# A change to a kernel

A Trainium2 kernel in raw Bass. Each change is traced through the code before it is run; then its result is given, and at the end why.

## The inputs

From the reference program:

~~~python
D_MODEL = 1024
BATCH = 1
SEQ = 512
DEPTH = 1
DEC_BATCH = 8
DEC_SEQ = 4
PAST_LEN = 256
PAGE_SIZE = 128
RET_HEADS = 4
RET_DK = 128
RET_DV = 128
RET_WIDTH = RET_HEADS * RET_DV
RET_CHUNK = 128
MOBA_HEADS = 8
MOBA_DH = 64
MOBA_WIDTH = MOBA_HEADS * MOBA_DH
MOBA_BLOCK = 256
MOBA_TOPK = 3
MOBA_QBLOCK = 128
N_GROUPS = 4
EXPERTS_PER_GROUP = 8
N_EXPERTS = N_GROUPS * EXPERTS_PER_GROUP
EXPERT_TOPK = 2
EXPERT_HIDDEN = 128
ALPHA = (2 * DEPTH) ** 0.25
BETA = (8 * DEPTH) ** -0.25
LN_EPS = 1e-5
W_IN = 4 * RET_WIDTH + 3 * MOBA_WIDTH + 2 * D_MODEL
kernel_name = "hybrid_retention_moba_hmoe_step"
F32 = jnp.float32
~~~

The reference program's inputs, by name, type and shape:

~~~text
x_prompt: float32 [1, 512, 1024]
x_sample: float32 [8, 4, 1024]
cache_k: float32 [1, 20, 128, 8, 64]
cache_v: float32 [1, 20, 128, 8, 64]
state_ret: float32 [1, 8, 4, 128, 128]
page_table: int32 [8, 2]
w_in: float32 [1, 1024, 5632]
b_merge: float32 [1, 2048]
gn_g: float32 [1, 512]
w_br_ret: float32 [1, 512, 1024]
w_br_moba: float32 [1, 512, 1024]
w_out: float32 [1, 1024, 1024]
ln1_g: float32 [1, 1024]
ln1_b: float32 [1, 1024]
w_router_group: float32 [1, 1024, 4]
b_router_group: float32 [1, 4]
w_router_expert: float32 [1, 4, 1024, 8]
b_router_expert: float32 [1, 4, 8]
w_exp_gate: float32 [1, 32, 1024, 128]
w_exp_up: float32 [1, 32, 1024, 128]
w_exp_down: float32 [1, 32, 128, 1024]
ln2_g: float32 [1, 1024]
ln2_b: float32 [1, 1024]
~~~

## The kernel

This version passes the check below. Parts that the changes do not touch are left out, as marked.

~~~python
from contextlib import ExitStack
import numpy as np
import concourse.bass as bass
from concourse import mybir
F32 = mybir.dt.float32
F32R = mybir.dt.float32r
I32 = mybir.dt.int32
U32 = mybir.dt.uint32
ALU = mybir.AluOpType
ACT = mybir.ActivationFunctionType
AX = mybir.AxisListType.X
P = 128
D = 1024
KD = D // P
NP, NS = 512, 32
T = NP + NS
HALF = T // 2
# ... lines 18 to 21 left out
RH, MH, DH = 4, 8, 64
G = 512
NE, NG, EPG = 32, 4, 8
CAP = 64
PAIRS = NE // 2
SLOTS = 11
# ... lines 28 to 44 left out
CO = {}
_o = 0
for _n, _w in _CW:
    CO[_n] = (_o, _w)
# ... lines 49 to 96 left out
        self.eng, self.sem, self.n = eng, sem, 0
# ... lines 98 to 105 left out
def hybrid_step(nc, xT_d, x_d, w_tiles, w_out_d, w_router, b_router, b_merge, gn_g, ln1_g, ln1_b, ln2_g, ln2_b,
# ... lines 107 to 109 left out
    with ExitStack() as ctx:
        def sb(name, shape, dt=F32):
            return ctx.enter_context(nc.sbuf_tensor(name, shape, dt))
        def sem(name):
            return ctx.enter_context(nc.semaphore(name))
        OM, TM = 0, 2560
        XT = TM + 5 * 2560
        FM = XT + KD * T
# ... lines 118 to 122 left out
        def under(pad, tensors):
            with ExitStack() as here:
                if pad:
                    here.enter_context(nc.sbuf_tensor(f"pad_{tensors[0][0]}", [P, pad], F32))
                return [here.enter_context(nc.sbuf_tensor(n, shape, F32R)) for n, shape in tensors]
        w_hi1, w_lo1 = under(0, [("w_hi1", [P, D]), ("w_lo1", [P, D])])
        o_r, = under(FM, [("o_parts", [P, 16, T])])
        M_LO, R_LO, M_HI, R_HI = 0, 4, 8, 12
        m_lo, = under(XT, [("merged_lo", [P, KD, T])])
        wo_early, = under(WO, [("w_out_early", [P, 5, 2, D])])
        arena = sb("arena", [P, ARENA])
        def tile3(base, a, b, rows=P):
            return arena[0:rows, base:base + a * b].rearrange("p (a b) -> p a b", a=a)
# ... lines 136 to 140 left out
        x_tm = tile3(0, TT, D)
        def expert(s):
            if s >= 8:
                return (cst[:, P:P + EW], scratch[:, 2048:2048 + EW],
# ... lines 145 to 147 left out
        xa_hi, xa_lo = under(0, [("xa_hi", [P, KD, T]), ("xa_lo", [P, KD, T])])
        wo_late, m_hi = under(0, [("w_out_late", [P, 3, 2, D]), ("merged_hi", [P, 2, KD, P])])
        work = sb("work", [P, 2 * KD * T])
        def wo_part(k, lo):
            return wo_early[:, k, lo, :] if k < 5 else wo_late[:, k - 5, lo, :]
        def wo_raw(k):
            return arena[:, WO + (2 * k + 1) * D:WO + (2 * k + 2) * D] if k < 5 else work[:, (2 * k - 9) * D:(2 * k - 8) * D]
        merged = tile3(XT, KD, T)
        kv_s = tile3(XT, 4, 1024)
        rst = arena[:, XT + 4096:XT + 4352].rearrange("p (u v) -> p u v", u=2)
# ... lines 158 to 162 left out
        picked = arena[:, RING:RING + 2 * TT * D].rearrange("p (t c n) -> p t c n", t=TT, c=2)
        dg = work[:, 0:1024].rearrange("p (c t n) -> p c t n", c=2, t=4)
        dgs = work[0:NS, 8192:8192 + 2 * NS].rearrange("p (c n) -> p c n", c=2)
# ... lines 166 to 177 stand in the diff
        sd = scratch[:, 2560:3840]
        qbd = scratch[:, 3840:4864].rearrange("p (c q) -> p c q", c=4)
        qds = scratch[:, 4864:4992].rearrange("p (h q) -> p h q", h=RH)
        sds = scratch[:, 4992:5120].rearrange("p (h q) -> p h q", h=RH)
# ... lines 182 to 187 left out
        kd4, rv4, rg4, xs = (arena[:, spare + n * P:spare + (n + 1) * P] for n in range(4))
        pt_n = tile3(spare + 512, 3, P)
        oTs = tile3(spare + 896, 4, NS)
# ... lines 191 to 198 stand in the diff
        logs = scratch[:, 2048:2048 + TT * 36].rearrange("p (t n) -> p t n", t=TT)
        rtr = scratch[:, 2304:5120]
        oh_lo = work[:, 0:2 * TT * P].rearrange("p (n q) -> p n q", n=2 * TT)
# ... lines 202 to 220 left out
        ps = ctx.enter_context(nc.psum_tensor("ps", [P, 8, 512], F32))
        def C(name, rows=P):
            o, w = CO[name]
            return cst[0:rows, o:o + w]
# ... lines 225 to 230 left out
        s_cst = sem("constants_loaded")
        s_pt = sem("page_table_loaded")
        s_kp = sem("key_pages_loaded")
        s_vp = sem("value_pages_loaded")
        s_mv = sem("sample_rows_moved")
        s_idle = sem("idle_written")
        s_rst = sem("head_state_stored")
        s_st = sem("states_loaded")
        s_sto = sem("states_stored")
        s_proj = sem("proj_done")
        s_pev = sem("proj_evacuated")
        s_tr = sem("group_transposed")
        s_trd = sem("token_major_written")
# ... lines 244 to 257 left out
        s_spl = sem("gate_and_branch_weights_split")
        s_tile = sem("gate_and_branch_tiles_done")
# ... lines 260 to 263 left out
        s_s = sem("scores_ready")
        s_su = sem("scores_used")
# ... lines 266 to 269 left out
        s_o = sem("products_ready")
# ... lines 271 to 276 left out
        s_cgs = sem("gates_ready")
        s_cb = sem("branches_done")
        s_cbu = sem("branches_used")
        s_mg = sem("merged_ready")
# ... lines 281 to 305 left out
        s_e = [sem(f"expert_gate_up_loaded{s}") for s in range(SLOTS)]
        s_ed = [sem(f"expert_down_loaded{s}") for s in range(SLOTS)]
# ... lines 308 to 337 left out
        lohi = sb("lohi", [P, 2, 2, TT], I32)
        def moba(p):
# ... lines 340 to 361 stand in the diff
            return {jb: n for n, jb in enumerate([jb for k, jb in ORDER if k == kind])}
        S_IDX, T_IDX, O_IDX = places("S"), places("T"), places("O")
        nS, nT, nO = len(S_IDX), len(T_IDX), len(O_IDX)
        EXP_IDX = {jb: n for n, jb in enumerate([jb for k, jb in ORDER if k == "S" and jb[0] in ("moba", "samp")])}
        def used(jb):
            return S_IDX[jb] + 1
        def turns_done(jb):
            return T_IDX[jb] + 1
        def done(*jb):
            return O_IDX[jb] + 1
        def logit(u, qb):
            return lg_m[:, u, L_OFF[qb]:L_OFF[qb] + P * (qb + 1)]
        def probs_t(u, kb):
# ... lines 375 to 382 stand in the diff
            return 6 + O_IDX[jb] % 2
        TILES = [("a", 0), ("b", 0), ("a", 1), ("b", 1)]
        for _n in range(KD):
# ... lines 386 to 391 stand in the diff
        def pair_slots(n):
            return 2 * n % SLOTS, (2 * n + 1) % SLOTS
        def wd(s, half):
            return expert(s)[:, 2 * D + half * 512:2 * D + (half + 1) * 512]
        @block.sync
        def _(sp):
# ... lines 398 to 444 left out
            def store_states(g):
                sp.wait_ge(s_su, used(("skv", g, 3)))
                sp.dma_start(sto[:, 4 * g:4 * g + 4], st.rearrange("k (b h) v -> k b h v", b=4)).then_inc(s_sto, 16)
            rpv = ret_prompt.rearrange("d b h k v -> (d b h) k v")
            def store_head(h):
                sp.wait_ge(s_ou, done("rets", h))
                sp.dma_start(rpv[h], rst[:, h % 2]).then_inc(s_rst, 16)
            def load_tile(m):
                kind, n = TILES[m]
                sp.dma_start(w_ring[:, m % 4, :], w_tile(TILE_AT[kind][n])).then_inc(s_w[m % 4], 16)
            sp.wait_ge(s_kst, 32)
            load_states(0)
# ... lines 457 to 464 left out
            sp.wait_ge(s_s, used(("samp", 0)))
# ... lines 466 to 471 left out
            sp.wait_ge(s_o, done("sampv", 0))
            key_pages(1)
            store_head(2)
            sp.wait_ge(s_s, used(("samp", 1)))
# ... lines 476 to 478 left out
            sp.wait_ge(s_su, used(("moba", 3, 1, 3)))
# ... lines 480 to 483 left out
            for m in range(4, 3 * KD):
                sp.wait_ge(s_spl, m - 3)
# ... lines 486 to 491 left out
            sp.wait_ge(s_tile, M_OF[("b", KD - 1)] + 1)
            for k in range(5, KD):
                load_wo(k)
            sp.wait_ge(s_tile, 3 * KD)
# ... lines 496 to 498 left out
            sp.wait_ge(s_mg, 10)
            sp.dma_start(ln_g, ln1_g.partition_broadcast(P)).then_inc(s_ln1, 16)
            sp.dma_start(ln_b, ln1_b.partition_broadcast(P)).then_inc(s_ln1, 16)
            GU = 2 * D
            def load_parts(s, rows):
                sp.dma_start(expert(s)[:, 0:GU], rows[:, 0:GU]).then_inc(s_e[s], 16)
                sp.dma_start(expert(s)[:, GU:EW], rows[:, GU:EW]).then_inc(s_ed[s], 16)
# ... lines 506 to 508 left out
            for t in range(TT):
                sp.wait_ge(s_x1, t + 1)
                rows = P if t < 4 else NS
                sp.dma_start(x1_d[t * P:t * P + rows], x_tm[0:rows, t, :]).then_inc(s_x1s, 16)
# ... lines 513 to 517 left out
            sp.wait_ge(s_nov, 1)
            sp.wait_ge(s_idx, 1)
            for s in (0, 1):
# ... lines 521 to 533 stand in the diff
            refill_down(10)
            sp.wait_ge(s_nov, 1)
            nov = sp.value_load(ev_i[0:1, 2 * OVP:2 * OVP + 1], min_val=0, max_val=OVP)
# ... lines 537 to 551 left out
                sp.wait_ge(s_fin, t + 1)
                sp.dma_start(y_prompt[0, t * P:(t + 1) * P, :], x_tm[:, t, :]).then_inc(s_out, 16)
            sp.wait_ge(s_finl, 1)
            sp.dma_start(y_sample.rearrange("b l n -> (b l) n"), x_tm[0:NS, 4, :]).then_inc(s_out, 16)
            sp.wait_ge(s_sto, 32)
            sp.wait_ge(s_x1s, 16 * TT)
            sp.wait_ge(s_rst, 64)
            sp.wait_ge(s_out, 16 * (2 + TT))
        @block.tensor
        def _(pe):
            mm = nc.tensor.matmul
            def tr(out, in_, rows):
                return nc.tensor.transpose(out, in_, ident[0:rows, 0:rows])
            def split_products(out, b, k_w, x_hi, x_lo, k_x, cols, start, stop):
                w = slice(k_w * P, (k_w + 1) * P)
                mm(out, w_hi[b][:, w], x_hi[:, k_x, cols], start=start, stop=False)
                mm(out, w_hi[b][:, w], x_lo[:, k_x, cols], start=False, stop=False)
                return mm(out, w_lo[b][:, w], x_hi[:, k_x, cols], start=False, stop=stop)
            def project_pieces(b, bank):
                n = KD // XQ
                for q in range(XQ):
                    pe.wait_ge(s_xs, q + 1)
                    for half in range(2):
                        for k in range(q * n, (q + 1) * n):
                            m = split_products(ps[:, bank + half, 0:HALF], b, k, xa_hi, xa_lo, k,
                                               slice(half * HALF, (half + 1) * HALF), k == 0, k == KD - 1)
                return m
            def project_split(b, bank, half, x_hi, x_lo):
                for k in range(KD):
                    m = split_products(ps[:, bank, 0:HALF], b, k, x_hi, x_lo, k,
                                       slice(half * HALF, (half + 1) * HALF), k == 0, k == KD - 1)
                return m
            pe.sem_inc(s_tr, 2)
            pe.sem_inc(s_gu, 1)
            def group(i, token_major):
                for j in range(4):
# ... lines 588 to 592 left out
                    else:
                        project_split(j % 2, 2 * (j % 2), 0, xa_hi, xa_lo)
                        project_split(j % 2, 2 * (j % 2) + 1, 1, xa_hi, xa_lo).then_inc(s_proj, 1)
# ... lines 596 to 613 left out
            pe.wait_ge(s_trd, 22)
            pe.wait_ge(s_fmc, 10)
            pe.wait_ge(s_cst, 16)
# ... lines 617 to 623 stand in the diff
                        m = mm(ps[0:NS, b, h * NS:(h + 1) * NS], fm[:, 4 * FM_OF[RK] + h, NP:T],
                               fm[:, 4 * FM_OF[RQ] + h, NP:T], start=True, stop=True)
                elif jb[0] == "moba":
                    _, p, u, qb = jb
                    rows = slice(u * DH, (u + 1) * DH)
                    m = mm(ps[:, b, 0:P * (qb + 1)], fm[rows, 4 * FM_OF[MQ] + p, qb * P:(qb + 1) * P],
                           fm[rows, 4 * FM_OF[MK] + p, 0:P * (qb + 1)], start=True, stop=True)
                elif jb[0] == "ret":
                    _, h, kb = jb
                    m = mm(ps[:, b, 0:NP - kb * P], fm[:, 4 * FM_OF[RK] + h, kb * P:(kb + 1) * P],
                           fm[:, 4 * FM_OF[RQ] + h, kb * P:NP], start=True, stop=True)
                elif jb[0] == "samp":
# ... lines 636 to 639 left out
                    for c in range(4):
                        for s in range(4):
                            mm(ps[NS * s:NS * (s + 1), b, past], qbd[:, c, (4 * g + s) * NS:(4 * g + s + 1) * NS],
                               kv_s[:, s, c * PAST:(c + 1) * PAST], start=c == 0, stop=c == 3, skip_group_check=True)
                    for c in range(4):
                        m = mm(ps[:, b, new], qbd[:, c, 4 * g * NS:4 * (g + 1) * NS],
                               fm[:, 4 * FM_OF[MK] + c, NP:T], start=c == 0, stop=c == 3, skip_group_check=True)
                else:
                    _, g, h = jb
                    rows = slice(h * NS, (h + 1) * NS)
# ... lines 650 to 652 left out
                    m = mm(ps[:, b, :], kd4[rows, :], vm[rows, :, :].rearrange("p s v -> p (s v)"),
                           start=True, stop=True)
                m.then_inc(s_s, 1)
            def turns(jb):
# ... lines 657 to 660 left out
                if jb[0] == "moba":
                    _, p, u, kb = jb
# ... lines 663 to 666 left out
                else:
                    g = jb[1]
                    new, past = new_past(g)
                    pe.wait_ge(s_exp, EXP_IDX[("samp", g)] + 1)
# ... lines 671 to 674 left out
            def products(jb):
# ... lines 676 to 679 left out
                if jb[0] == "pv":
                    p = jb[1]
                    for kb in range(4):
                        pe.wait_ge(s_tu, turns_done(("moba", p, 1, kb)))
# ... lines 684 to 686 left out
                elif jb[0] == "reto":
                    h = jb[1]
                    pe.wait_ge(s_su, used(("ret", h, 3)))
                    for qb in range(4):
                        for kb in range(qb + 1):
                            o = KT_OFF[kb] + (qb - kb) * P
                            m = mm(ps[:, b, qb * P:(qb + 1) * P], sd[:, o:o + P], rv_t[:, kb, h * P:(h + 1) * P],
                                   start=kb == 0, stop=kb == qb)
                elif jb[0] == "rets":
                    h = jb[1]
                    pe.wait_ge(s_kdec, 1)
                    for kb in range(4):
                        m = mm(ps[:, b, 0:P], rk_t[:, kb, h * P:(h + 1) * P], rv_t[:, kb, h * P:(h + 1) * P],
                               start=kb == 0, stop=kb == 3)
                elif jb[0] == "cross":
                    g = jb[1]
                    if g == 0:
                        pe.wait_ge(s_su, used(("inner",)))
                        for h in range(RH):
                            mm(ps[h * NS:(h + 1) * NS, b, 0:P], sds[0:NS, h, :], rv_t[0:NS, 4, h * P:(h + 1) * P],
# ... lines 707 to 709 left out
                    for s in range(4):
                        for h in range(RH):
                            m = mm(ps[h * NS:(h + 1) * NS, b, 0:P], qm[:, s, h, :], st[:, 4 * s + h, :],
                                   start=g == 1 and s == 0, stop=s == 3, skip_group_check=True)
                elif jb[0] == "sampv":
                    g = jb[1]
                    pe.wait_ge(s_tu, turns_done(("samp", g)))
                    pe.wait_ge(s_vp, 128 * (g + 1))
                    for pg in range(NPG):
                        for s in range(4):
                            mm(ps[NS * s:NS * (s + 1), b, :], pt_n[:, pg, NS * s:NS * (s + 1)],
                               kv_s[:, s, pg * 512:(pg + 1) * 512], start=pg == 0, stop=False, skip_group_check=True)
                    m = mm(ps[:, b, :], pt_n[0:NS, 2, :], mv_t[0:NS, 4, :], start=False, stop=True, skip_group_check=True)
                else:
                    g = jb[1]
                    pe.wait_ge(s_ou, done("sampv", g))
                    for c in range(4):
                        m = mm(ps[:, b, c * 16:(c + 1) * 16], om_s[:, c * P:(c + 1) * P], C("fold"), start=True, stop=True)
                m.then_inc(s_o, 1)
# ... lines 729 to 741 stand in the diff
                elif kind == "T":
                    turns(jb)
                elif kind == "O":
                    products(jb)
                elif kind == "G":
# ... lines 747 to 760 left out
            def branches(m):
                n = TILES[m][1]
                pe.wait_ge(s_spl, m + 1)
# ... lines 764 to 767 left out
                for br_, (hi, lo) in enumerate(((R_HI, R_LO), (M_HI, M_LO))):
                    for half in range(2):
                        cols = slice(half * HALF, (half + 1) * HALF)
# ... lines 771 to 781 stand in the diff
                    gate(m)
            def turn_x1(t):
                r = P if t < 4 else NS
# ... lines 785 to 789 left out
            def router(t):
                r = P if t < 4 else NS
                pe.wait_ge(s_x1c, t + 1)
                for k in range(KD):
                    m = mm(ps[0:r, 6, t * 36:(t + 1) * 36], x1T[:, t % 2, k, 0:r], wr[:, k, :],
# ... lines 795 to 797 left out
            pe.wait_ge(s_cgs, 16)
            pe.wait_ge(s_cbu, 9)
            for t in range(TT):
# ... lines 801 to 803 left out
                for half in range(2):
                    out, cols = ps[0:r, 2 * (t % 2) + half, :], slice(half * 512, (half + 1) * 512)
                    for k in range(KD):
                        if t == 0 and half == 0:
                            if k == 0:
                                pe.wait_ge(s_ml, 1)
                            elif k == KD - 1:
# ... lines 811 to 813 left out
                        elif half == 0 and k == 0:
                            pe.wait_ge(s_ml, t + 2)
                        hi, lo = m_hi[:, t % 2, k, 0:r], m_lo[:, k, t * P:t * P + r]
                        mm(out, hi, wo_part(k, 0)[:, cols], start=k == 0, stop=False)
# ... lines 818 to 829 left out
            sel = rtr[:, 0:TT * NE].rearrange("p (t e) -> p t e", t=TT)
# ... lines 831 to 859 left out
            def down(n, slots, u, loaded=True):
                pe.wait_ge(s_hc, n + 1)
                for s in range(2) if loaded else ():
                    pe.wait_ge(s_ed[slots[s]], 16 * ((2 * n + s) // SLOTS + 1))
# ... lines 864 to 905 left out
            for t in range(TT):
# ... lines 907 to 913 left out
                for half in range(2):
                    cols = slice(half * 512, (half + 1) * 512)
# ... lines 916 to 920 left out
        def _(act):
            A = nc.scalar.activation
# ... lines 923 to 926 left out
            for q in range(XQ):
                k = slice(q * KD // XQ, (q + 1) * KD // XQ)
                act.wait_ge(s_xT[q], 16)
                A(xa_hi[:, k, :], xT[:, k, :], ACT.Identity).then_inc(s_xh, 1)
            act.dma_start(pt_i[:], page_table).then_inc(s_pt, 16)
            act.dma_start(bm[:], b_merge).then_inc(s_par, 16)
# ... lines 933 to 951 left out
            A(rg_t[:, 0:4, :], rg_t[:, 0:4, :], ACT.Silu)
            A(rg_t[0:NS, 4, :], rg_t[0:NS, 4, :], ACT.Silu).then_inc(s_sig, 1)
            for g in (MQ, RQ):
                for j in range(4):
                    act.wait_ge(s_proj, 4 * g + j + 1)
                    A(fm[:, 4 * FM_OF[g] + j, :].rearrange("p (h c) -> p h c", h=2),
                      ps[:, 2 * (j % 2):2 * (j % 2) + 2, 0:HALF], ACT.Identity,
# ... lines 959 to 961 left out
            def biases(p):
                if p == 0:
                    act.wait_ge(s_sp, 27)
                else:
                    act.wait_ge(s_su, used(("moba", p - 1, 1, 3)))
                for u in range(2):
                    m = A(bt[:, u], C("dist"), ACT.Identity, scale=SLOPES[2 * p + u])
                m.then_inc(s_bt, 1)
            def probs(jb):
                act.wait_ge(s_su, used(jb))
                if jb[0] == "moba":
                    _, p, u, qb = jb
                    l, at = logit(u, qb), 4 * u + qb
                    A(l, l, ACT.Exp, bias=nmax[:, at:at + 1], scale=-1.0, accum_out=ssum[:, at:at + 1]).then_inc(s_exp, 1)
                else:
                    A(lg_s[:], lg_s[:], ACT.Exp, bias=nmax_s, scale=-1.0, accum_out=ssum_s).then_inc(s_exp, 1)
            def copy_probs(jb):
                act.wait_ge(s_t, turns_done(jb))
                b = t_bank(T_IDX[jb])
                if jb[0] == "moba":
                    _, p, u, kb = jb
                    if p > 0:
                        act.wait_ge(s_o, done("pv", p - 1))
                    A(probs_t(u, kb), ps[:, b, 0:NP - kb * P], ACT.Identity).then_inc(s_tu, 1)
                else:
                    if jb[1] > 0:
# ... lines 988 to 993 stand in the diff
                    probs(jb)
                elif kind == "B" and jb[0] < 4:
                    biases(jb[0])
                elif kind == "T":
                    copy_probs(jb)
                elif kind == "O" and jb[0] == "pv":
                    act.wait_ge(s_o, O_IDX[jb] + 1)
                    A(o_r[:, M_HI + jb[1], 0:NP], ps[:, o_bank(jb), :], ACT.Identity).then_inc(s_ohm, 1)
                elif kind == "O" and jb == ("sel", 1):
# ... lines 1003 to 1019 stand in the diff
                cols = slice(t * P, (t + 1) * P) if t < 4 else slice(NP, T)
# ... lines 1021 to 1028 stand in the diff
            def merged_high(t, k0=0, k1=KD):
                r = P if t < 4 else NS
# ... lines 1031 to 1037 stand in the diff
                    wo_high((m - 11) // 2)
            for k in range(5, KD):
                wo_high(k)
            act.wait_ge(s_mg, KD - 1 + 2)
            merged_high(0, 0, KD - 1)
            act.wait_ge(s_mg, KD + 2)
            merged_high(0, KD - 1, KD)
            merged_high(1)
            def std(n, r):
                act.wait_ge(s_var, n + 1)
                A(lsd[0:r, n:n + 1], lmv[0:r, n % 2, 1:2], ACT.Sqrt, bias=C("eps", r)).then_inc(s_std, 1)
            for t in range(TT):
# ... lines 1050 to 1052 left out
                std(t, r)
# ... lines 1054 to 1056 left out
                for q in range(2):
                    m = A(x1T[:, t % 2, 4 * q:4 * q + 4, 0:r],
# ... lines 1059 to 1061 left out
            A(dgl, dgl, ACT.Exp).then_inc(s_gexp, 1)
            act.wait_ge(s_gexp_i, 2)
            A(dm, dm, ACT.Exp).then_inc(s_gexp, 1)
            act.wait_ge(s_idx, 1)
            for c in range(2):
                A(dgs[:, c], ident[0:NS, 0:NS], ACT.Identity, scale=wts[0:NS, c, 4:5])
            A(scaled_id, ident, ACT.Identity, scale=ALPHA).then_inc(s_dg, 1)
# ... lines 1069 to 1075 left out
            def silu(n, u):
                act.wait_ge(s_gu, n + 2)
                A(sg[:, u], ps[:, 2 + u, 0:P], ACT.Silu).then_inc(s_sl, 1)
            def copy_hidden(n, u):
                act.wait_ge(s_ht, n + 1)
                A(hidT[:, u], ps[:, 2 + u, 2 * P:3 * P], ACT.Identity).then_inc(s_hc, 1)
# ... lines 1082 to 1091 left out
            A(yo[:, 1, 512:1024], ps[:, 7, :], ACT.Identity).then_inc(s_yl, 1)
# ... lines 1093 to 1103 left out
            for t in range(TT):
                std(TT + t, P if t < 4 else NS)
                if t < 4:
                    act.wait_ge(s_cen, t + 1)
                    act.wait_ge(s_rs, t + 1)
                    A(x_tm[:, t, :], x_tm[:, t, :], ACT.Identity, scale=lsd[:, TT + t:TT + t + 1]).then_inc(s_nrm, 1)
        @block.gpsimd
        def _(pool):
            pv = nc.gpsimd
# ... lines 1113 to 1134 left out
            pv.tensor_tensor(rg_t[0:NS, 4, :], rg_t[0:NS, 4, :], gng[0:NS], ALU.mult).then_inc(s_rg, 1)
# ... lines 1136 to 1158 left out
            pool.wait_ge(s_o, done("cross", 0))
            pool.wait_ge(s_s, used(("skv", 0, 3)))
# ... lines 1161 to 1163 left out
            def gather(dst, at, done):
                pv.indirect_dma_start(dst, None, x1_d, bass.IndirectOffsetOnAxis(at.bitcast(U32), 0),
                                      bounds_check=T - 1, oob_is_err=False).then_inc(done, 16)
            def scatter(at, src, done):
                pv.indirect_dma_start(rows_d, bass.IndirectOffsetOnAxis(at.bitcast(U32), 0), src, None,
                                      bounds_check=ROWS - 1, oob_is_err=False).then_inc(done, 16)
# ... lines 1170 to 1186 left out
            with pool.If(nov > 0):
                with pool.Fori(0, nov) as i:
# ... lines 1189 to 1192 left out
                    pv.tensor_tensor(idle[:], C("eps"), C("eps"), ALU.add).then_inc(s_idle, 1)
# ... lines 1194 to 1196 left out
                    pv.tensor_tensor(idle[:], C("eps"), C("eps"), ALU.add).then_inc(s_idle, 1)
# ... lines 1198 to 1200 left out
                    pv.tensor_tensor(idle[:], C("eps"), C("eps"), ALU.add).then_inc(s_ovd, 1)
            for t in range(TT - 1):
                pool.wait_ge(s_nrm, t + 1)
                pv.tensor_tensor(x_tm[:, t, :], x_tm[:, t, :], ln_b, ALU.add).then_inc(s_fin, 1)
        @block.vector
        def _(dve):
# ... lines 1207 to 1209 left out
            dve.sem_inc(s_mg, 2)
# ... lines 1211 to 1213 left out
            def split_weights(b, j, loaded, split_before, done):
                dve.wait_ge(s_w[j], loaded)
                v.tensor_copy(w_hi[b][:], w_ring[:, j, :]).then_inc(s_hi, 1)
                dve.wait_ge(s_hi, split_before + 1)
                v.tensor_tensor(w_lo[b][:], w_ring[:, j, :], w_hi[b][:].bitcast(F32), ALU.subtract).then_inc(done, 1)
# ... lines 1219 to 1241 left out
            def scores(jb):
                bank = s_bank(jb)
                dve.wait_ge(s_s, used(jb))
# ... lines 1245 to 1247 left out
                elif jb[0] == "moba":
                    _, p, u, qb = jb
                    w, at = P * (qb + 1), 4 * u + qb
                    if p > 0:
                        dve.wait_ge(s_t, turns_done(("moba", p - 1, u, 3)))
# ... lines 1253 to 1255 left out
                elif jb[0] == "samp":
                    g = jb[1]
                    if g > 0:
                        dve.wait_ge(s_t, turns_done(("samp", 0)))
                    m = v.tensor_tensor_reduce(lg_s[:], ps[:, bank, 0:NS + PAST], C("sbias")[:, NS * g:NS * g + NS + PAST],
                                               -1.0, BIG, ALU.add, ALU.min, nmax_s)
                elif jb[0] == "ret":
                    _, h, kb = jb
                    w = NP - kb * P
                    if h > 0:
                        dve.wait_ge(s_o, done("reto", h - 1))
                    m = v.tensor_tensor(sd[:, KT_OFF[kb]:KT_OFF[kb] + w], ps[:, bank, 0:w],
                                        C("decay").rearrange("p (h n) -> p h n", h=RH)[:, h, 0:w], ALU.mult)
                else:
                    _, g, h = jb
                    dve.wait_ge(s_o, done("cross", g))
# ... lines 1272 to 1274 left out
                m.then_inc(s_su, 1)
            def invert(jb):
                if jb[0] == "moba":
                    _, p, u = jb
                    dve.wait_ge(s_exp, EXP_IDX[("moba", p, u, 3)] + 1)
# ... lines 1280 to 1286 left out
            def products(jb):
                bank = o_bank(jb)
                dve.wait_ge(s_o, O_IDX[jb] + 1)
                if jb[0] == "pv":
                    p = jb[1]
                    dve.wait_ge(s_ohm, p + 1)
                    m = v.tensor_tensor(o_r[:, M_LO + p, 0:NP], ps[:, bank, :], o_r[:, M_HI + p, 0:NP].bitcast(F32),
                                        ALU.subtract)
                elif jb[0] == "reto":
                    h = jb[1]
                    v.tensor_copy(rk_t[:, 0:4, h * P:(h + 1) * P], ps[:, bank, :].rearrange("p (t n) -> p t n", t=4))
                    for qb in range(4):
                        m = v.bn_stats(gstat[:, 4 * h + qb, :], ps[:, bank, qb * P:(qb + 1) * P])
                elif jb[0] == "rets":
                    h = jb[1]
                    if h >= 2:
                        dve.wait_ge(s_rst, 16 * (h - 1))
                    m = v.tensor_copy(rst[:, h % 2], ps[:, bank, 0:P])
                elif jb[0] == "cross":
                    if jb[1] == 0:
                        m = v.tensor_copy(xs, ps[:, bank, 0:P])
                    else:
                        m = v.tensor_tensor(xs, xs, ps[:, bank, 0:P], ALU.add)
                elif jb[0] == "sampv":
                    if jb[1] > 0:
                        dve.wait_ge(s_o, done("sel", 0))
# ... lines 1313 to 1319 left out
                if jb[0] == "reto":
                    dve.wait_ge(s_ou, done(*jb))
# ... lines 1322 to 1325 left out
                elif jb == ("cross", 1):
                    dve.wait_ge(s_ou, done(*jb))
                    ch.link(v.bn_stats(gstat[:, 4 * RH, :], xs))
                    v.bn_aggr(gmv[:, 4 * RH, :], gstat[:, 4 * RH, :])
            def norm_rows():
# ... lines 1331 to 1340 left out
                n = 4 * RH
                ch.link(v.tensor_scalar(xs, xs, gmv[:, n, 0:1], gstd[:, n:n + 1], ALU.subtract, ALU.mult))
# ... lines 1343 to 1355 stand in the diff
                elif kind == "R":
                    invert(jb)
                elif kind == "O":
                    products(jb)
                elif (kind, jb) == ("N", ("rows",)):
# ... lines 1361 to 1367 stand in the diff
                cols = slice(t * P, (t + 1) * P) if t < 4 else slice(NP, T)
                if t == 2:
# ... lines 1370 to 1376 stand in the diff
            def merge(n):
                dve.wait_ge(s_cgs, 2 * n + 2)
                dve.wait_ge(s_tile, M_OF[("r", n)] + 1)
                mg = merged[:, n, :].rearrange("p (h c) -> p h c", h=2)
                tb = t_b.rearrange("p (h c) -> p h c", h=2)
                g = gate_s[:, n % 2].rearrange("p m (h c) -> p m h c", h=2)
                dve.wait_ge(s_mg, n + 2)
                v.tensor_tensor(mg, g[:, 0], ps[:, 4:6, 0:HALF], ALU.mult)
                v.tensor_tensor(tb, g[:, 1], ps[:, 6:8, 0:HALF], ALU.mult).then_inc(s_cbu, 1)
                dve.wait_ge(s_cbu, n + 2)
                v.tensor_tensor(mg, mg, tb, ALU.add).then_inc(s_mg, 1)
# ... lines 1388 to 1390 left out
            def merged_low(t, n, k0=0, k1=KD):
                cols = slice(t * P, t * P + (P if t < 4 else NS))
# ... lines 1393 to 1399 stand in the diff
                if 13 <= m <= 21 and m % 2 == 1:
                    wo_low((m - 13) // 2)
# ... lines 1402 to 1444 left out
            sel = tmp(0, TT, NE)
# ... lines 1446 to 1487 left out
            tt_(sel, s1.rearrange(flat), s2.rearrange(flat), ALU.add).then_inc(s_msk, 1)
# ... lines 1489 to 1595 left out
            def centre(t):
# ... lines 1597 to 1599 left out
                for q in range(2):
                    cols = slice(q * 512, (q + 1) * 512)
# ... lines 1602 to 1667 left out
~~~

## The check

Each version is built for the chip and then run in the instruction-level simulator with its race detector on. The run must end, and the outputs must be finite and agree with the reference within bounds. A version can fail by a data race, a semaphore race, a deadlock, NaN or inf, wrong values, a read of memory that it has not written, or a refusal by the build. The simulator fills memory that was never written with NaN and refuses most reads of bytes that still belong to an earlier tile.

## Change 1, to the kernel above

~~~diff
--- before.py
+++ after.py
@@ -166,12 +166,13 @@
         scaled_id = work[:, 8256:8256 + P]
         w_ring = sb("w_ring", [P, 4, D])
         xg = [work[:, 0:1024], work[:, 1024:2048], w_ring[:, 3, :], work[:, 7168:8192]]
+        w_hi2, w_lo2 = under(CO["decay"][0], [("w_hi2", [P, D]), ("w_lo2", [P, D])])
         cst = sb("cst", [P, NCONST])
         wr = sb("wr", [P, KD, NG + NE])
         br = sb("br", [P, NG + NE])
         bm = sb("bm", [P, 16])
         w_hi0, w_lo0 = under(3072, [("w_hi0", [P, D]), ("w_lo0", [P, D])])
-        w_hi, w_lo = [w_hi0, w_hi1], [w_lo0, w_lo1]
+        w_hi, w_lo = [w_hi0, w_hi1, w_hi2], [w_lo0, w_lo1, w_lo2]
         scratch = sb("scratch", [P, 5120])
         small = sb("small", [P, 2, 9])
         lg_m = scratch[:, 0:2560].rearrange("p (u n) -> p u n", u=2)
@@ -191,8 +192,8 @@
         lg_s = sb("lg_s", [P, NS + PAST])
         gng = arena[:, 2048:2048 + G]
         stage = scratch[:, 0:1088].rearrange("p (u t) -> p u t", u=2)
-        gate_s = scratch[:, 0:2176].rearrange("p (u m t) -> p u m t", u=2, m=2)
-        t_b = scratch[:, 2176:2720]
+        gate_s = scratch[:, 2560:4736].rearrange("p (u m t) -> p u m t", u=2, m=2)
+        t_b = scratch[:, 0:544]
         x1T = scratch[:, 3072:5120].rearrange("p (u k t) -> p u k t", u=2, k=KD)
         ln_g = scratch[:, 0:1024]
         ln_b = scratch[:, 1024:2048]
@@ -340,22 +341,26 @@
             return [("S", ("moba", p, u, qb)) for qb in range(4) for u in range(2)] + [("B", (p + 1,))]
         def ret(h):
             return [("S", ("ret", h, kb)) for kb in range(4)]
-        def turned(p):
-            return [("T", ("moba", p, u, kb)) for u in range(2) for kb in range(4)]
         def inv(p):
             return [("R", ("moba", p, u)) for u in range(2)]
         def skv(g):
             return [("S", ("skv", g, h)) for h in range(RH)]
         def O(*jb):
             return [("O", jb)]
-        ORDER = ([("S", ("inner",))] + moba(0) + [("S", ("samp", 0))] + O("cross", 0) + inv(0) + skv(0)
-                 + [("R", ("samp", 0))] + turned(0)
-                 + moba(1) + ret(0) + O("pv", 0) + O("rets", 0) + inv(1) + [("T", ("samp", 0))] + O("reto", 0)
-                 + ret(1) + O("sampv", 0) + O("rets", 1) + turned(1) + O("sel", 0) + O("reto", 1)
-                 + moba(2) + ret(2) + O("pv", 1) + [("S", ("samp", 1))] + O("rets", 2) + inv(2) + O("cross", 1)
-                 + O("reto", 2) + ret(3) + [("R", ("samp", 1))] + turned(2) + O("rets", 3) + skv(1) + O("reto", 3)
-                 + moba(3) + O("pv", 2) + [("T", ("samp", 1)), ("N", ("std",)), ("W", (0,))] + inv(3) + O("sampv", 1)
-                 + [("N", ("rows",))] + turned(3) + O("sel", 1) + [("G", (0,))] + O("pv", 3))
+        def turned(p, u):
+            return [("T", ("moba", p, u, kb)) for kb in range(4)]
+        def fill(m):
+            return [("G", (m,))]
+        def fill_weights(m):
+            return [("W", (m,))]
+        ORDER = ([("S", ("inner",))] + moba(0) + [("S", ("samp", 0))] + O("cross", 0) + ret(0) + inv(0) + O("rets", 0)
+                 + turned(0, 0) + skv(0) + O("reto", 0) + turned(0, 1) + [("R", ("samp", 0))]
+                 + moba(1) + ret(1) + O("pv", 0) + [("T", ("samp", 0))] + O("rets", 1) + O("sampv", 0) + inv(1)
+                 + O("reto", 1) + turned(1, 0) + ret(2) + O("sel", 0) + turned(1, 1) + O("rets", 2) + O("reto", 2)
+                 + moba(2) + ret(3) + O("pv", 1) + [("S", ("samp", 1))] + O("rets", 3) + inv(2) + O("reto", 3)
+                 + turned(2, 0) + O("cross", 1) + skv(1) + turned(2, 1) + [("R", ("samp", 1))] + fill_weights(0)
+                 + moba(3) + O("pv", 2) + [("T", ("samp", 1)), ("N", ("std",))] + fill(0) + inv(3) + O("sampv", 1)
+                 + turned(3, 0) + fill_weights(1) + [("N", ("rows",))] + turned(3, 1) + fill(1) + O("sel", 1) + O("pv", 3))
         KT_OFF = [0, 512, 896, 1152]
         L_OFF = [0, 128, 384, 768]
         def places(kind):
@@ -375,8 +380,9 @@
             return pt[:, u, KT_OFF[kb]:KT_OFF[kb] + NP - kb * P]
         def new_past(g):
             return (slice(0, NS), slice(NS, NS + PAST)) if g == 0 else (slice(PAST, PAST + NS), slice(0, PAST))
+        LATE = S_IDX[("moba", 3, 0, 0)]
         def s_bank(jb):
-            return S_IDX[jb] % 4
+            return S_IDX[jb] % (4 if S_IDX[jb] < LATE else 2)
         def t_bank(n):
             return 4 + n % 2
         def o_bank(jb):
@@ -386,6 +392,10 @@
             TILES += [("r", _n)] + ([("a", _n + 2), ("b", _n + 2)] if _n + 2 < KD else [])
         TILE_AT = {"a": [28 + n for n in range(KD)], "b": [36 + 2 * n for n in range(KD)],
                    "r": [37 + 2 * n for n in range(KD)]}
+        def w_buf(m):
+            return 2 if m == 0 or m % 2 == 1 else 1
+        def g_bank(m):
+            return 2 if m < 2 or TILES[m][0] == "b" else 0
         M_OF = {tile: m for m, tile in enumerate(TILES)}
         def wgu(s, k):
             return expert(s)[:, 2 * k * P:2 * (k + 1) * P]
@@ -521,13 +531,18 @@
                 load_parts(8 + s, experts_d[8 + s])
             def next_experts(n):
                 return [e + SLOTS for e in (2 * n, 2 * n + 1) if e + SLOTS < NE]
+            QUEUED = 2
+            def landed(sems, e):
+                sp.wait_ge(sems[e % SLOTS], 16 * (e // SLOTS + 1))
             def refill_down(n):
                 sp.wait_ge(s_dn, n + 1)
                 for e in next_experts(n):
+                    landed(s_ed, e - QUEUED)
                     sp.dma_start(expert(e % SLOTS)[:, GU:EW], experts_d[e][:, GU:EW]).then_inc(s_ed[e % SLOTS], 16)
             for n in range(11):
                 sp.wait_ge(s_gu, n + 2)
                 for e in next_experts(n):
+                    landed(s_e, e - QUEUED)
                     sp.dma_start(expert(e % SLOTS)[:, 0:GU], experts_d[e][:, 0:GU]).then_inc(s_e[e % SLOTS], 16)
                 if n > 0:
                     refill_down(n - 1)
@@ -617,7 +632,9 @@
             def scores(jb):
                 k = S_IDX[jb]
                 b = s_bank(jb)
-                if k >= 4:
+                if k >= LATE:
+                    pe.wait_ge(s_su, k - 1)
+                elif k >= 4:
                     pe.wait_ge(s_su, k - 3)
                 if jb[0] == "inner":
                     for h in range(RH):
@@ -729,13 +746,17 @@
             def gate(m):
                 kind, n = TILES[m]
                 pe.wait_ge(s_spl, m + 1)
-                if m < 2:
+                if m == 0:
+                    pe.wait_ge(s_su, LATE)
+                elif m == 1:
+                    pe.wait_ge(s_cgs, 1)
+                elif m == 2:
                     pe.wait_ge(s_su, nS)
                 else:
                     pe.wait_ge(s_cgs, 2 * n - 1 if kind == "a" else 2 * n)
-                b = 0 if kind == "a" else 2
-                project_split(m % 2, b, 0, xa_hi, xa_lo)
-                project_split(m % 2, b + 1, 1, xa_hi, xa_lo).then_inc(s_tile, 1)
+                b = g_bank(m)
+                project_split(w_buf(m), b, 0, xa_hi, xa_lo)
+                project_split(w_buf(m), b + 1, 1, xa_hi, xa_lo).then_inc(s_tile, 1)
             for kind, jb in ORDER:
                 if kind == "S":
                     scores(jb)
@@ -771,11 +792,11 @@
                         for k in range(4):
                             w = slice((4 * br_ + k) * P, (4 * br_ + k + 1) * P)
                             out = ps[:, 4 + 2 * br_ + half, 0:HALF]
-                            mm(out, w_hi[m % 2][:, w], o_r[:, hi + k, cols], start=k == 0, stop=False)
-                            mm(out, w_hi[m % 2][:, w], o_r[:, lo + k, cols], start=False, stop=False)
-                            x = mm(out, w_lo[m % 2][:, w], o_r[:, hi + k, cols], start=False, stop=k == 3)
+                            mm(out, w_hi[w_buf(m)][:, w], o_r[:, hi + k, cols], start=k == 0, stop=False)
+                            mm(out, w_hi[w_buf(m)][:, w], o_r[:, lo + k, cols], start=False, stop=False)
+                            x = mm(out, w_lo[w_buf(m)][:, w], o_r[:, hi + k, cols], start=False, stop=k == 3)
                 x.then_inc(s_tile, 1)
-            for m in range(1, 3 * KD):
+            for m in range(2, 3 * KD):
                 if TILES[m][0] == "r":
                     branches(m)
                 else:
@@ -988,6 +1009,16 @@
                         act.wait_ge(s_o, done("sampv", 0))
                     A(pt_n[:, 0:2, :].rearrange("p k q -> p (k q)"), ps[:, b, 0:2 * P], ACT.Identity)
                     A(pt_n[0:NS, 2, :], ps[0:NS, b, 2 * P:3 * P], ACT.Identity).then_inc(s_tu, 1)
+            def gate_values(m):
+                kind, n = TILES[m]
+                u = 0 if kind == "a" else 1
+                act.wait_ge(s_tile, m + 1)
+                if m == 0:
+                    act.wait_ge(s_o, done("reto", 3))
+                if n >= 2:
+                    act.wait_ge(s_mg, 2 + n - 1)
+                A(gate_s[:, n % 2, u].rearrange("p (h c) -> p h c", h=2), ps[:, g_bank(m):g_bank(m) + 2, 0:HALF], ACT.Sigmoid,
+                  bias=bm[:, 8 * u + n:8 * u + n + 1]).then_inc(s_cgs, 1)
             biases(0)
             for kind, jb in ORDER:
                 if kind == "S" and jb[0] in ("moba", "samp"):
@@ -1003,17 +1034,11 @@
                     act.wait_ge(s_ou, done("sel", 1))
                     act.wait_ge(s_qs, 1)
                     A(o_r[:, M_HI:M_HI + 4, NP:T], oTs, ACT.Identity).then_inc(s_otc, 1)
+                elif kind == "G":
+                    gate_values(jb[0])
                 elif (kind, jb) == ("N", ("std",)):
                     act.wait_ge(s_gst, 1)
                     A(gstd[:], gmv[:, :, 1], ACT.Sqrt, bias=C("eps")).then_inc(s_gsq, 1)
-            def gate_values(m):
-                kind, n = TILES[m]
-                u = 0 if kind == "a" else 1
-                act.wait_ge(s_tile, m + 1)
-                if n >= 2:
-                    act.wait_ge(s_mg, 2 + n - 1)
-                A(gate_s[:, n % 2, u].rearrange("p (h c) -> p h c", h=2), ps[:, 2 * u:2 * u + 2, 0:HALF], ACT.Sigmoid,
-                  bias=bm[:, 8 * u + n:8 * u + n + 1]).then_inc(s_cgs, 1)
             for t in range(TT):
                 act.wait_ge(s_ot, t + 1)
                 b = t_bank(nT + t)
@@ -1021,8 +1046,6 @@
                 r = P if t < 4 else NS
                 A(o_r[:, R_HI:R_HI + 4, cols], ps[:, b, 0:4 * r].rearrange("p (c n) -> p c n", c=4), ACT.Identity
                   ).then_inc(s_otc, 1)
-                if t == 0:
-                    gate_values(0)
             def wo_high(k):
                 act.wait_ge(s_wo[k], 16)
                 A(wo_part(k, 0), wo_raw(k), ACT.Identity).then_inc(s_woh, 1)
@@ -1031,7 +1054,7 @@
                 if t >= 2:
                     act.wait_ge(s_y, t - 1)
                 A(m_hi[:, t % 2, k0:k1, 0:r], merged[:, k0:k1, t * P:t * P + r], ACT.Identity).then_inc(s_mh, 1)
-            for m in range(1, 3 * KD):
+            for m in range(2, 3 * KD):
                 if TILES[m][0] != "r":
                     gate_values(m)
                 if 11 <= m <= 19 and m % 2 == 1:
@@ -1343,13 +1366,14 @@
                 v.tensor_tensor(xs, xs, rg4, ALU.mult).then_inc(s_gn, 1)
             def split_tile(m):
                 if m == 0:
-                    dve.wait_ge(s_o, max(done("reto", 3), done("cross", 1)))
-                    dve.wait_ge(s_s, used(("samp", 1)))
+                    dve.wait_ge(s_su, used(("ret", 3, 3)))
                 elif m == 1:
+                    dve.wait_ge(s_tile, 1)
+                elif m == 2:
                     dve.wait_ge(s_o, done("pv", 3))
                 else:
                     dve.wait_ge(s_tile, m - 1)
-                split_weights(m % 2, m % 4, 16 * (8 + m // 4), 28 + m, s_spl)
+                split_weights(w_buf(m), m % 4, 16 * (8 + m // 4), 28 + m, s_spl)
             for kind, jb in ORDER:
                 if kind == "S":
                     scores(jb)
@@ -1361,7 +1385,7 @@
                     norm_rows()
                 elif kind == "W":
                     split_tile(jb[0])
-            split_tile(1)
+            split_tile(2)
             for t in range(TT):
                 r = P if t < 4 else NS
                 b = t_bank(nT + t)
@@ -1370,7 +1394,7 @@
                     dve.wait_ge(s_otc, 1)
                     v.tensor_tensor(o_r[:, M_LO:M_LO + 4, NP:T], oTs, o_r[:, M_HI:M_HI + 4, NP:T].bitcast(F32),
                                     ALU.subtract).then_inc(s_olo, 1)
-                    split_tile(2)
+                    split_tile(3)
                 dve.wait_ge(s_otc, t + 2)
                 v.tensor_tensor(o_r[:, R_LO:R_LO + 4, cols], ps[:, b, 0:4 * r].rearrange("p (c n) -> p c n", c=4),
                                 o_r[:, R_HI:R_HI + 4, cols].bitcast(F32), ALU.subtract).then_inc(s_olo, 1)
@@ -1393,7 +1417,7 @@
                 dve.wait_ge(s_mh, n)
                 v.tensor_tensor(m_lo[:, k0:k1, cols], merged[:, k0:k1, cols],
                                 m_hi[:, t % 2, k0:k1, 0:P if t < 4 else NS].bitcast(F32), ALU.subtract).then_inc(s_ml, 1)
-            for m in range(3, 3 * KD):
+            for m in range(4, 3 * KD):
                 split_tile(m)
                 if TILES[m - 2][0] == "r":
                     merge(TILES[m - 2][1])
~~~

### Trace

**Step 1. The hunks, in order.**
- `w_hi2, w_lo2 = under(CO["decay"][0], ...)`: a third weight pair under `cst`; `w_hi`, `w_lo` grow to three.
- `gate_s` moves from scratch 0:2176 to 2560:4736; `t_b` moves from 2176:2720 to 0:544.
- `ORDER` is rebuilt; `turned` takes a half; G and W entries exist for tiles 0 and 1.
- `LATE` and `s_bank`: moba 3 scores use banks 0 and 1.
- `w_buf` and `g_bank` choose the weight pair and gate bank.
- Sync: `landed` waits before expert refills.
- PE: waits in `scores` and `gate`, banks, buffers, loop from 2.
- ACT: `gate_values` moves up and gains a `reto 3` wait; loop from 2.
- DVE: `split_tile` waits and buffers change; calls become 2, 3, then range(4, 24).

**Step 2. Does the third weight pair destroy a live constant?** It covers 2048 floats from the start of `decay`. The reader takes `C("decay")` as `p (h n)` with four heads and up to 512 columns, so decay has at least 2048 columns and no neighbour is covered. `dist`, `eps`, `fold` and `sbias` survive. The printed decay reader is DVE, last at ret 3 kb 3. Tile 0 is split on the same engine after `dve.wait_ge(s_su, used(("ret", 3, 3)))`, and that wait closes it. Expert slot 8 also lies in `cst`, but its load follows the `s_idx` wait, long after tile 23.

**Step 3. Buffer rotation.** Tiles 0, 1, 2, 3, 4, 5 use pairs 2, 2, 1, 2, 1, 2.
- Tile 1 rewrites pair 2 after `s_tile >= 1`, so gate 0 has completed.
- Tile 3 waits for `s_tile >= 2`, gate 1 done.
- Tile 4 waits for 3, which covers tile 2 in pair 1.
- Tile 23 waits for 22, so tile 21 is done.
- - Tile 2 is the first gate tile in pair 1, arena 0:2048, and waits for pv 3, the last reader of `pt` there.

Every reuse has its wait.

**Step 4. Score banks.** Scores before moba 3 are 1+8+1+4+4+8+4+4+8+4+1+4 = 51, so `LATE` is 51 and `nS` is 59. Score 51 uses bank 1 and waits for 50 uses, covering scores 0 to 49; score 50 sits in bank 2. Score 52 uses bank 0 and waits for 51. Score 58 uses bank 0 and waits for 57, covering 56. No conflict at the switch.

**Step 5. Gate banks.** Gate 0 writes banks 2 and 3 after `s_su >= 51`; all four-bank scores are consumed and later ones stay in 0 and 1. Gate 1 reuses 2 and 3 after `s_cgs >= 1`. Gate 2 takes 0 and 1 after 59 uses. Gate 3 waits for `s_cgs >= 2`, gate 5 for 3, gate 6 for 4, each the read of that bank's last gate. The last gates, 20 (a,7) and 21 (b,7), wait for 13 and 14, matching the 13th and 14th reads. The bank × quadrant collision rule on the Trainium skill's PSUM page is therefore met.

**Step 6. Is scratch 2560:4736 free when ACT writes it?** It covers `sd` (2560:3840) and most of `qbd` (3840:4864). PE last reads `sd` at reto 3 and `qbd` at samp 1, which is earlier on PE. `act.wait_ge(s_o, done("reto", 3))` comes before the first write, and `s_tile >= 1` is later still. `t_b` covers `lg_m`; merge 0 waits for r tile 0, behind every turn on PE. `ln_g` loads over `t_b` only at `s_mg >= 10`, merge 7 done. `x1T` follows merging. Free.

**Step 7. Reordered products.** `sd`: reto 0, 1, 2 precede ret 1, 2, 3. `rk_t`: each rets h precedes reto h, so DVE overwrites only after PE read. `lg_m`: both halves of turned p precede moba p+1. `pt`: pv p precedes turned(p+1, 0). Inverses p precede moba p+1, so the maxima and sums are not overwritten early. `rst`: rets 2 and 3 keep their `s_rst` waits. R entries and exponentials keep their relative order.

**Step 8. Does ACT's square root see cross 1?** Cross 1 now follows reto 3, and its `bn_aggr(gmv[:, 4 * RH, :], ...)` has no increment. The producer of `s_gst` is left out; if it sits at reto 3, `act.wait_ge(s_gst, 1)` alone would miss this write. ACT has, however, already executed `probs` for moba 3, which waits on `s_su` up to 59. Those increments come from DVE instructions after the `bn_aggr`. The Trainium skill's PSUM page gives VectorE a strict FIFO queue and says an engine-attached update fires on completion, and DVE's page starts the next op, if it is held, only after the pipe empties. So the write has landed. DVE's own later read in `norm_rows` is behind the same chain.

**Step 9. Is there a cycle among the engines?** DVE runs W0, moba 3, pv 2, inv 3, sampv 1, W1, rows, sel 1, pv 3. PE's gate 0 needs only W0. ACT reaches G0 after all exponentials and the samp 1 copy, so DVE's inv 3 and PE's sampv 1 are not blocked by it. W1 needs gate 0 done, already ahead of sampv 1 on PE. PE's gate 1 needs W1 and `s_cgs >= 1`, both reachable. ACT's G1 needs gate 1; DVE's rows needs the earlier square root. Split 3 sits inside the transpose loop and asks for `s_tile >= 2`, given by gate 1 in `ORDER`. No printed cycle.

**Step 10. Hidden producers for moved work.** W0 now precedes moba 3 and needs `s_w[0] >= 128`. The issue of `load_tile(0)` is left out; if it came after sync's wait on moba 3's last use, DVE would stop. `w_ring` is a separate tensor, so nothing printed ties its load to moba 3. Similarly, rets 0 now precedes skv 0 and waits on `s_kdec`, whose increment is left out. Pool's wait on skv(0,3) is printed, but whether the decay precedes it is not. Both remain open risks without a printed fault.

**Step 11. Sync positions.** It waits for samp 0, sampv 0, rets 2, samp 1, then moba 3, and the new order yields these: key pages 1 are issued before `store_head(2)`, and samp 1 follows rets 2 on PE. Everything finished before moba 3 in the old order is still finished before it.

**Step 12. Expert refills.** e = 11 waits for slot 9 at 16, e = 12 for slot 10 at 16, e = 13 for slot 0 at 32, e = 31 for e = 29, slot 7, at 48. Each awaited load was issued earlier; the issue of slot 10's first load is left out. The down refills run 0 to 10 in the same order. These waits only delay.

**Step 13. Weighing.** No printed line gives a race, a bank conflict or a cycle. The riskiest new access is the split of tile 0 over decay, closed by `dve.wait_ge(s_su, used(("ret", 3, 3)))`; next is `gate_s` over `sd`, closed by the reto 3 wait. A hang through the unseen tile load or `s_kdec` is the leading remaining danger. The forecast is a pass.

Verdict before the run: it passes the check (chance of passing: 79 in 100).

### Result

The version failed with a semaphore race.

~~~text
SemaphoreRace: DVE (I-5432) waits for semaphore $116 head_state_stored >= 16, which can be met by SP (I-406) (incremented it to 16) and also by SP (I-408) (incremented it to 32): on hardware the wait may pass after either.
~~~

## Trying a fix

The DVE wait is `dve.wait_ge(s_rst, 16 * (h - 1))` at rets 2, where it asks for 16. The SP stores of heads 0 and 1 raise the count to 16 and 32. Their increments come separately from several rings, so some of head 1's can replace missing ones of head 0. The old ORDER put rets 2 behind samp 1; likely its key pages, issued behind both stores, proved both landed. The new ORDER puts `O("rets", 2)` before samp 1 and removes that proof. The repair must count both stores: 32 at rets 2. Head 2's store then follows that wait through `s_ou`, so rets 3's 32 is safe too. Head 1's store precedes `key_pages(1)` and needs only rets 1, so changing the DVE wait leaves SP's order alone.

~~~diff
--- before.py
+++ after.py
@@ -1324,5 +1324,5 @@
                     h = jb[1]
                     if h >= 2:
-                        dve.wait_ge(s_rst, 16 * (h - 1))
+                        dve.wait_ge(s_rst, 32)
                     m = v.tensor_copy(rst[:, h % 2], ps[:, bank, 0:P])
                 elif jb[0] == "cross":
~~~

At 32 the wait counts every increment that can exist before rets 2 is used; head 2 can only add afterwards, and the last SP wait still totals 64. The new risk is a stall if an unprinted SP wait before head 1's store needs rets 2 or later work; the printed waits there need only samp 0 and earlier work. A second fault behind this one, around the early split of tile 0 or `s_kdec`, is the larger doubt. Chance of passing: 72 in 100.

The patched version passed the check.

The run confirms that 32 is reached, so store 1 precedes `store_head(2)`, and so `key_pages(1)`; the cause had guessed that from left-out lines. It was not run on a chip. The fault is cured with more order than needed: rets 2 also waits for store 1, though its slot needs only store 0. "The repair must count both stores" is too strong: a separate semaphore for each of the two slots would also identify store 0. Why the old order passed stays unproven. "need only samp 0 and earlier work" is false: `store_head(1)` waits for rets 1.

## Why change 1 failed

An increment that a wait did not count is safe when ordered after the wait or after the increments it counted; store 1's was ordered after neither. The Trainium skill's DMA page says two DMAs in flight on one semaphore can fill a count together. On a chip, rets 2 could then overwrite slot 0 of `rst` before store 0 has read all of it (not run). Before the change `moba(2)` and samp 1 lay between rets 1 and rets 2; whether they gave an ordering, the printed lines do not settle.

The trace in hindsight. Step 7 went wrong: "`rst`: rets 2 and 3 keep their `s_rst` waits." It assumed that a kept wait still identifies one store. The new `ORDER` has `O("rets", 1)` and `O("rets", 2)` with no `moba(2)` between them, which called for recounting who can raise the counter before rets 2.

Step 8 reaches "So the write has landed." partly by the pipe emptying, which the argument does not need. The Trainium skill's VectorE page says the DRAIN is not a data-visibility fence, and that a same-engine read after write can be stale. The increments that ACT awaits are attached to the moba 3 scores, DVE instructions behind the `bn_aggr` of cross 1, and fire on completion in the order of the strict FIFO queue, so the conclusion is supported by those increments and not by the DRAIN. No run reports a fault there, and the patched version leaves it unchanged. Step 13's "No printed line gives a race" rests on the error of step 7: `store_head` and the DVE wait, both printed, show one semaphore shared by all the stores. It then ranked unseen loads as the main risk.

To carry over. When a reorder moves a wait on a semaphore that several DMAs increment, list every one of them and check that each increment that the wait does not count is ordered after the wait or after the increments that it counts, unless something earlier has already proved to the waiting engine that all of them landed. An intermediate total over two unordered DMAs does not show that the first has finished.
